# A change to a kernel

A Trainium2 kernel in raw Bass for eight cores. Each change is traced through the code before it is run; then its result is given, and at the end why.

## The inputs

From the reference program:

~~~python
D_MODEL = 1024
BATCH = 1
SEQ = 2048
DEPTH = 1
N_MEM = 256
GLA_HEADS = 4
GLA_DK = D_MODEL // 16
GLA_DV = D_MODEL // 8
GLA_RANK = 16
GLA_GATE_NORM = 16.0
GLA_CHUNK = 64
SB_HEADS = 4
SB_DH = D_MODEL // 16
SB_BLOCK = 128
SB_GROUPS = 8
MEM_HEADS = 4
MEM_DH = D_MODEL // 16
GLA_QK_W = GLA_HEADS * GLA_DK
GLA_V_W = GLA_HEADS * GLA_DV
SB_W = SB_HEADS * SB_DH
MEM_W = MEM_HEADS * MEM_DH
D_MIX = GLA_V_W + SB_W + MEM_W
SPLIT_NAMES = ("gla_q", "gla_k", "gla_v", "gla_gate", "gla_alpha",
               "sb_q", "sb_k", "sb_v", "sb_gate", "mem_q", "mem_gate")
SPLIT_SIZES = (GLA_QK_W, GLA_QK_W, GLA_V_W, GLA_V_W, GLA_RANK,
               SB_W, SB_W, SB_W, SB_W, MEM_W, MEM_W)
D_IN = 3088
ALPHA = (2.0 * DEPTH) ** 0.25
BETA = (8.0 * DEPTH) ** -0.25
LN_EPS = 1e-5
RMS_EPS = 1e-6
kernel_name = "gla_stickbreaking_memxattn_deepnorm_hybrid"
_drawn_inputs = setup_inputs
def setup_inputs(seed: int = 0) -> dict:
    key = jax.random.key(seed)
    ks = jax.random.split(key, 10)
    x = jax.random.normal(ks[0], (BATCH, SEQ, D_MODEL), jnp.float32)
    mem = jax.random.normal(ks[1], (BATCH, N_MEM, D_MODEL), jnp.float32)
    col_scale = np.full((D_IN,), D_MODEL ** -0.5, np.float32)
    off = 0
    for name, n in zip(SPLIT_NAMES, SPLIT_SIZES):
        if name in ("gla_v", "sb_v"):
            col_scale[off:off + n] *= BETA
        off += n
    w_in = jax.random.normal(ks[2], (DEPTH, D_MODEL, D_IN), jnp.float32) * jnp.asarray(col_scale)
    w_alpha2 = jax.random.normal(ks[3], (DEPTH, GLA_RANK, GLA_QK_W), jnp.float32) * GLA_RANK ** -0.5
    b_alpha = 0.1 * jax.random.normal(ks[4], (DEPTH, GLA_QK_W), jnp.float32)
    gla_norm_w = 1.0 + 0.02 * jax.random.normal(ks[5], (DEPTH, GLA_DV), jnp.float32)
    mkv_scale = np.concatenate([np.full((MEM_W,), D_MODEL ** -0.5, np.float32),
                                np.full((MEM_W,), D_MODEL ** -0.5 * BETA, np.float32)])
    w_mem_kv = jax.random.normal(ks[6], (DEPTH, D_MODEL, 2 * MEM_W), jnp.float32) * jnp.asarray(mkv_scale)
    w_out = jax.random.normal(ks[7], (DEPTH, D_MIX, D_MODEL), jnp.float32) * (D_MIX ** -0.5 * BETA)
    ln_g = 1.0 + 0.02 * jax.random.normal(ks[8], (DEPTH, D_MODEL), jnp.float32)
    ln_b = 0.02 * jax.random.normal(ks[9], (DEPTH, D_MODEL), jnp.float32)
    return {"x": x, "mem": mem, "w_in": w_in, "w_alpha2": w_alpha2, "b_alpha": b_alpha,
            "gla_norm_w": gla_norm_w, "w_mem_kv": w_mem_kv, "w_out": w_out,
            "ln_g": ln_g, "ln_b": ln_b}
def setup_inputs(seed=0):
    import zlib
    import numpy as np
    out = dict(_drawn_inputs(seed))
    spreads = {}
    factors = {'mem': 6.657,
     'b_alpha': 6.255,
     'gla_norm_w': 43.02,
     'w_mem_kv': 5.744,
     'ln_g': 8.984,
     'ln_b': 8.555}
    for name, (base, spread) in spreads.items():
        noise = np.random.default_rng([zlib.crc32(name.encode()), seed]).standard_normal(out[name].shape)
        drawn = base * np.exp(spread * noise) if base else spread * noise
        out[name] = __import__('jax').numpy.asarray(drawn.astype(out[name].dtype))
    for name, factor in factors.items():
        out[name] = (out[name] * factor).astype(out[name].dtype)
    return out
~~~

## The kernel

This version passes the check below. Parts that the changes do not touch are left out, as marked.

~~~python
import concourse.bass as bass
from concourse import mybir
from concourse.alu_op_type import AluOpType as ALU
from contextlib import ExitStack
F32 = mybir.dt.float32
F32R = mybir.dt.float32r
I32 = mybir.dt.int32
AX = mybir.AxisListType
ACT = mybir.ActivationFunctionType
CORES = 8
P = 128
T = 2048
D = 1024
KC = D // P
OWN = T // CORES
TILES = OWN // P
NPAIR = T // OWN
NPRE = NPAIR - 1
BANK = 512
N_MEM = 256
GLA_H, DK, DV, RANK = 4, 64, 128, 16
SB_H, DH = 4, 64
MEM_H = 4
PAIRS = GLA_H // 2
W = PAIRS * P
# ... lines 26 to 35 left out
LEVELS = [64, 32, 16, 8, 4, 2, 1]
NL = len(LEVELS)
NF = NL + 2
TO_END, FROM_START = NL, NL + 1
# ... lines 40 to 45 stand in the diff
RAW = KC // 2 * VKA
def load_table(nc, table):
    nc.scalar.add_instruction(mybir.InstLoadActFuncSet(name=nc.get_next_instruction_name(), ins=[], outs=[],
                                                       act_func_set_id=table))
# ... lines 50 to 60 stand in the diff
    place = {"ga": "x1", "gk": "va", "gq": "vb", "mq": "x1", "km": "va", "vm": "vb", "sq": "x1", "gv0": "x0"}
    reader = {"mq": "ga", "km": "gk", "vm": "gq", "sq": "mq", "wvka0": "km", "gv0": "vm", "wvka1": "vm", "next": "sq"}
# ... lines 63 to 74 stand in the diff
        ga_raw = sb("ga_raw", [P, KC * RANK])
        qk = sb("qk", [P, TILES, 2 * W])
        third_raw = sb("third_raw", [P, RAW])
        mq_pad = [w[:, 0].rearrange("p k c -> p (k c)").rearrange("p (h t) -> p h t", t=OWN) for w in wk]
# ... lines 79 to 85 stand in the diff
        unit = sb("unit", [P, P])
        gsum = logit
# ... lines 88 to 96 left out
        kd_ps = bank[:, 1, 0:W]
        mo_ps = bank[:, 1, :].rearrange("p (s c) -> p s c", s=TILES)
# ... lines 99 to 105 stand in the diff
        pads_set, mask_step, att_set, spread_set, unit_set = (sem(n) for n in (
            "pads_set", "mask_step", "att_set", "spread_set", "unit_set"))
# ... lines 108 to 115 stand in the diff
            "s_ready", "max_done", "top_done", "exp_done", "pt_ready", "pt_done", "mo_ready", "inv_done", "mo_read"))
        block = ctx.enter_context(nc.Block())
        BY_ACT = ("mq", "km", "sq")
# ... lines 119 to 122 left out
        def places(name):
            at = place[name]
            if at[0] == "x":
                return [flat(x[:, int(at[1])]) for x in (x_hi, x_lo)]
            n = "ab".index(at[1])
            return [flat(w[:, n * KC // 2:(n + 1) * KC // 2, :])[:, 0:2 * D] for w in wvka]
        def split_done(name):
            return (split_pool, BY_POOL.index(name) + 1) if name in BY_POOL else (split, BY_DVE.index(name) + 1)
        def raw_of(n):
            return x_raw[:, n % RS, :] if n % RS < 2 else third_raw[:, :]
        def parts(name):
# ... lines 134 to 142 stand in the diff
            if name == "wk":
                return raw[:, 0:2 * D], *(w[:, :, :, :].rearrange("p a k c -> p (a k c)") for w in wk)
            if name.startswith("wvka"):
                n = int(name[4:])
                return raw, *(flat(w[:, n * KC // 2:(n + 1) * KC // 2, :]) for w in wvka)
            return raw[:, 0:2 * D], *places(name)
# ... lines 149 to 158 left out
        def head_rows(h):
            return slice(h % 2 * DK, h % 2 * DK + DK)
        @block.sync
        def _(sp):
# ... lines 163 to 179 stand in the diff
                    sp.wait_ge(*split_done(LOADS[n - RS]))
                sp.dma_start(raw_of(n)[:, 0:dram[name].shape[-1]], dram[name]).then_inc(loaded[n % RS], 16)
        @block.gpsimd
        def _(pool):
            nc.gpsimd.memset(places("ga")[0][:, 0:KC * P].bitcast(F32), 0.0).then_inc(pads_set, 1)
# ... lines 185 to 190 left out
            nc.gpsimd.memset(ident[:], 0.0).then_inc(made, 1)
# ... lines 192 to 195 left out
            nc.gpsimd.affine_select(out=ident[:], in_=ident[:], compare_op=ALU.not_equal, fill=1.0, base=0,
                                    pattern=[[-1, P]], channel_multiplier=1).then_inc(made, 1)
            nc.gpsimd.affine_select(out=later[:], in_=later[:], compare_op=ALU.is_gt, fill=0.0, base=0,
# ... lines 199 to 218 stand in the diff
                    rows = slice(part * DH, (part + 1) * DH)
                    nc.gpsimd.tensor_copy(sel[rows, half, half * DH:(half + 1) * DH], ident[rows, rows]).then_inc(made, 1)
            pool.wait_ge(made, 10)
            for name in BY_POOL:
                pool.wait_ge(rounded, item_at[name] + 1)
                raw, hi, lo = parts(name)
                nc.gpsimd.tensor_tensor(lo, raw, hi.bitcast(F32), ALU.subtract).then_inc(split_pool, 1)
        @block.scalar
        def _(act):
            load_table(nc, EXP_LN_SET)
            def round_item(name):
# ... lines 230 to 237 stand in the diff
                if name == "wk":
                    act.wait_ge(s_ready, TILES)
                if name in reader:
                    act.wait_ge(acc_ready, unit_at[reader[name]] + 1)
                raw, hi, _ = parts(name)
                nc.scalar.activation(hi, raw, ACT.Copy).then_inc(rounded, 1)
            def take(name):
                act.wait_ge(acc_ready, unit_at[name] + 1)
                acc = of_unit(name)
                if name == "km":
                    last = nc.scalar.activation(km[0], acc, ACT.Copy)
                else:
                    to = q_both if name == "sq" else mq_pad[0]
                    for half in range(2):
                        rows = slice(half * DH, (half + 1) * DH)
                        last = nc.scalar.activation(to[rows, half::2, :], acc[rows], ACT.Copy)
                last.then_inc(act_taken, 1)
            def softplus():
                view = soft[:, :, :].rearrange("p a t -> p (a t)")
                act.wait_ge(logit_taken, 1)
                nc.scalar.activation(view, logit[:, :, :].rearrange("p a t -> p (a t)"), ACT.Abs).then_inc(abs_taken, 1)
# ... lines 259 to 285 left out
            def spread_queries(s):
                act.wait_ge(m_done, s + 1)
# ... lines 288 to 291 left out
                for l, c in enumerate(LEVELS):
# ... lines 293 to 297 left out
                    if l % 2 or l == NL - 1:
                        last.then_inc(spread_done, 1)
            for q in range(XQ):
# ... lines 301 to 310 stand in the diff
            round_item("mq")
            take_g(0)
# ... lines 313 to 320 stand in the diff
            spread_queries(0)
            round_item("sq")
            take("km")
# ... lines 324 to 327 left out
            nc.scalar.activation(kd[:, :], kd_ps, ACT.Copy).then_inc(natural, 1)
# ... lines 329 to 338 left out
        def _(dve):
            def split_item(name):
                dve.wait_ge(rounded, item_at[name] + 1)
                raw, hi, lo = parts(name)
                nc.vector.tensor_tensor(lo, raw, hi.bitcast(F32), ALU.subtract).then_inc(split, 1)
            def take(name):
                acc = of_unit(name)
                if name in BY_ACT:
                    dve.wait_ge(act_taken, act_count(name))
                else:
                    dve.wait_ge(acc_ready, unit_at[name] + 1)
                if name in ("sq", "mq"):
                    hi, lo = (q_both, q_both) if name == "sq" else mq_pad
                    for half in range(2):
                        rows = slice(half * DH, (half + 1) * DH)
                        to = slice((1 - half) * DH, (2 - half) * DH) if name == "sq" else rows
                        last = nc.vector.tensor_tensor(lo[to, half::2, :], acc[rows], hi[rows, half::2, :].bitcast(F32),
                                                       ALU.subtract)
                elif name == "km":
                    last = nc.vector.tensor_tensor(km[1], acc, km[0].bitcast(F32), ALU.subtract)
                elif name in ("gk", "gq"):
                    at = 0 if name == "gk" else W
                    for a in range(2):
                        last = nc.vector.tensor_copy(qk[:, :, at + a * P:at + (a + 1) * P],
                                                     acc[:, a, :].rearrange("p (s t) -> p s t", t=P))
                elif name == "vm":
                    last = nc.vector.tensor_copy(vm, acc)
                elif name == "ga":
                    last = nc.vector.tensor_copy(low[:, :], acc[0:2 * RANK, 0, :])
                else:
                    last = nc.vector.tensor_copy(gv[:, :, 0:2 * P], acc)
                last.then_inc(evacuated, 1)
# ... lines 371 to 385 left out
            def multiply(s):
                dve.wait_ge(fac_done, s + 1)
                dve.wait_ge(evacuated, unit_at["gq"] + 1)
                for l, c in enumerate(LEVELS):
                    view = blocks(fac[:, s, l, :], c)
# ... lines 391 to 395 left out
                nc.vector.tensor_tensor(qs[:, s, :], qk[:, s, W:2 * W], fac[:, s, FROM_START, :], ALU.mult).then_inc(m_done, 1)
            def overlay(s, first, end):
                dve.wait_ge(made, 6)
                dve.wait_ge(att_set, 1)
                dve.wait_ge(mask_step, 1 + 2 * NL)
                for l in range(first, end):
                    if l:
                        dve.wait_ge(overlaid, s * (NL + 1) + l)
                    dve.wait_ge(lev_ready, 5 * s + l // 2 + 1 if l < NL else 5 * s + 5)
                    if l == NL:
                        ins_ = nc.vector.copy_predicated(
                            att[:, s], ident[:, :].bitcast(I32).rearrange("p (h t) -> p h t", h=1).to_broadcast([P, GLA_H, P]),
                            kq_ps.rearrange("p (h t) -> p h t", t=P))
                    else:
# ... lines 410 to 416 stand in the diff
            for q in range(XQ):
# ... lines 418 to 435 stand in the diff
            dve.wait_ge(la_done, 1)
            dve.wait_ge(unit_set, 1)
            for s in range(TILES):
                for a in range(PAIRS):
                    cols = slice(s * P, (s + 1) * P)
# ... lines 441 to 459 stand in the diff
            maxima(1)
            overlay(1, 0, 4)
            take_memory(0)
            take("gv0")
            overlay(1, 4, NL + 1)
            split_item("next")
# ... lines 466 to 474 stand in the diff
                acc, at = units_ps[u % NB], MEM if name in ("km", "vm") else X_OWN
                if name == "sk":
                    whi, wlo = (w[:, :, :, :].rearrange("p a k c -> p (a k c)") for w in wk)
                elif name != "sv":
                    whi, wlo = places(name)
# ... lines 480 to 490 stand in the diff
                            if name == "sv":
                                ws = (w[:, k, 0:HW] for w in wvka)
                            else:
                                ws = (w[:, k * 2 * P:(k + 1) * 2 * P] for w in (whi, wlo))
                            for n, (w, x) in enumerate(three_passes(*ws, x_hi[:, at, k], x_lo[:, at, k])):
                                last = nc.tensor.matmul(acc[:, i * 2 * P:(i + 1) * 2 * P], x[:, i * P:(i + 1) * P], w,
# ... lines 497 to 504 stand in the diff
                                last = nc.tensor.matmul(acc[:, a * OWN:(a + 1) * OWN], w, x,
                                                        start=(k == 0 and n == 0), stop=(k == KC - 1 and n == 2))
                last.then_inc(acc_ready, 1)
            def logits():
                pe.wait_ge(dec_loaded, 48)
                pe.wait_ge(evacuated, unit_at["ga"] + 1)
                for a in range(PAIRS):
                    last = nc.tensor.matmul(logit_ps[:, a * OWN:(a + 1) * OWN], w2[:, a * P:(a + 1) * P], low[:, :],
                                            start=True, stop=True)
                last.then_inc(logit_ready, 1)
            def scores(s):
                pe.wait_ge(evacuated, unit_at["km"] + 1)
# ... lines 517 to 540 left out
            def level_bank(s, b):
                pe.wait_ge(spread_done, 4 * s + b + 1)
                if 4 * s + b >= 2:
                    before, of = divmod(4 * s + b - 2, 4)
                    pe.wait_ge(overlaid, before * (NL + 1) + min(2 * of + 2, NL))
                for l in range(2 * b, min(2 * b + 2, NL)):
                    for a in range(PAIRS):
                        at = (l % 2) * W + a * P
# ... lines 549 to 551 left out
            def keys_queries(s):
                if s:
                    pe.wait_ge(overlaid, s * (NL + 1))
# ... lines 555 to 562 left out
            def turn_keys():
                pe.wait_ge(made, 6)
                pe.wait_ge(m_done, 1)
# ... lines 566 to 575 stand in the diff
            scores(0)
            level_bank(0, 0)
# ... lines 578 to 596 left out
def stick_prefix(nc, ins, x_hi, x_lo, x_raw, wk, wvka, q_both, v_ps, kt_ps, ident, k_all, ga_all, o_sb, gate):
    NUNIT = NPAIR * SB_H
    SIG, PROD = 2, 3
    RS = 2
    NG = len(GATE_COLS)
# ... lines 602 to 604 left out
    with ExitStack() as ctx:
        sb = lambda n, s, d=F32: ctx.enter_context(nc.sbuf_tensor(n, s, d))
        ps = lambda n, s: ctx.enter_context(nc.psum_tensor(n, s, F32))
        sem = lambda n: ctx.enter_context(nc.semaphore(n))
# ... lines 609 to 617 left out
        loaded = [sem(f"pre_loaded{s}") for s in range(RS)]
        gw_rounded, gw_split, gate_ready, gate_sig, gate_taken = (sem(n) for n in (
            "gw_rounded", "gw_split", "gate_ready", "gate_sig", "gate_taken"))
        x_rounded, x_split = sem("pre_x_rounded"), sem("pre_x_split")
# ... lines 622 to 889 left out
            def run(todo, first, end):
                for n in range(first, min(end, len(todo))):
                    out, a, b, start, stop, wait, signal = todo[n]
                    if wait and wait[1]:
                        pe.wait_ge(*wait)
                    last = nc.tensor.matmul(out, a, b, start=start, stop=stop)
                    if signal:
                        last.then_inc(signal, 1)
# ... lines 898 to 957 left out
def gla_prefix(nc, ins, x_hi, x_lo, x_words, wk, k_all, ga_all, ident, later, ones, sel, state, gate, gv, mem_out, o_sb, w_raw, loads):
    with ExitStack() as ctx:
        sb = lambda n, s, d=F32: ctx.enter_context(nc.sbuf_tensor(n, s, d))
        ps = lambda n, s: ctx.enter_context(nc.psum_tensor(n, s, F32))
        sem = lambda n: ctx.enter_context(nc.semaphore(n))
# ... lines 963 to 971 left out
        x_hi, x_lo = by_token(x_hi), by_token(x_lo)
        low_t = sb("low_t", [STACK, NPRE * OWN], F32R)
        w2_raw, w2 = sb("w2_raw", [STACK, GLA_H * DK]), sb("w2_parts", [STACK, GLA_H * DK], F32R)
# ... lines 975 to 989 left out
        logit_ready, abs_done, exp_done, ln_done, la_done = (sem(n) for n in (
# ... lines 991 to 993 left out
        x_rounded, x_split, m_done = sem("xn_rounded"), sem("xn_split"), sem("gm_done")
        mt_taken = [sem("mt_taken_act"), sem("mt_taken_dve")]
        later_loaded = sem("later_loaded")
# ... lines 997 to 1004 stand in the diff
        def summed(p):
            return 2 * p + 1 + 2 * max(p - 1, 0)
        def low_columns(b):
            cols = slice(b * BANK, min((b + 1) * BANK, NPRE * OWN))
            return cols, mt[0:RANK].rearrange("p k c -> p (k c)")[:, cols]
        @block.sync
        def _(sp):
            sp.dma_start(w2_raw[:, :], ins["w_decay"]).then_inc(w2_loaded, 16)
            for p in range(NPRE):
                if p >= 3:
                    sp.wait_ge(x_split, 2 * (p - 2))
                if p:
                    sp.dma_start(x_raw[p % 2], ins["x_pre"][p]).then_inc(x_loaded[p % 2], 16)
                with nc.allow_non_contiguous_dma(reason="128 weights, once"):
                    for place, src in loads[p:p + 1] if p < NPRE - 1 else loads[p:]:
                        sp.dma_start(place, src).then_inc(later_loaded, 16)
            sp.wait_ge(kd_done, K_READ)
            sp.dma_start(wv_raw[0], ins["w_gv"][0]).then_inc(wv_loaded, 16)
            sp.wait_ge(x_split, 2 * (NPRE - 2))
            sp.dma_start(wv_raw[1], ins["w_gv"][1]).then_inc(wv_loaded, 16)
# ... lines 1025 to 1130 left out
        def _(dve):
# ... lines 1132 to 1165 left out
            def gate_ahead(signal, first, ps, order):
                dve.wait_ge(signal, 1)
                parts, view = ps.rearrange(order, s=TILES), gate[:, :, first:first + 2, :]
# ... lines 1169 to 1178 left out
            nc.vector.tensor_copy(gv[:, :, 2 * P:4 * P], v1_ps).then_inc(v1_taken, 1)
            log_decay(2)
            for p in range(NPRE):
# ... lines 1182 to 1190 left out
                if p + 2 < NPRE:
                    split_la(p + 2)
# ... lines 1193 to 1199 stand in the diff
                nc.vector.tensor_tensor(lo[:, n], w_raw[:, k], hi[:, n].bitcast(F32), ALU.subtract).then_inc(w_split, 1)
            dve.wait_ge(m_done, NPRE)
# ... lines 1202 to 1204 left out
            for half in range(2):
                rows = slice(half * DK, (half + 1) * DK)
                nc.vector.tensor_copy(state[rows, 0, :, :], s_ps[rows, :, half * DV:(half + 1) * DV]).then_inc(s_done, 1)
# ... lines 1208 to 1210 left out
        def _(pe):
# ... lines 1212 to 1216 left out
            def logits(p):
                pe.wait_ge(low_done, p // 2 + 1)
                if p == 0:
                    pe.wait_ge(w2_split, 1)
                if p >= 2:
                    pe.wait_ge(la_done, p - 1)
                for i in range(2):
                    at = (2 * p + i) * P
                    last = nc.tensor.matmul(logit[:, p % 2, i * W:(i + 1) * W], low_t[:, at:at + P], w2[:, :],
                                            start=True, stop=True)
                last.then_inc(logit_ready, 1)
# ... lines 1228 to 1314 left out
def subtract_references(nc, fac, n):
    g = fac[:, n, FROM_START, :]
    for l, c in enumerate(LEVELS):
        gm = g.rearrange("p (n h c) -> p n h c", h=2, c=c)[:, :, 0:1, c - 1:c].rearrange("p n a b -> p n (a b)")
        view = lambda ap: ap.rearrange("p (n c) -> p n c", c=2 * c)
        nc.gpsimd.tensor_tensor(view(fac[:, n, l, :]), view(g), gm.to_broadcast([P, W // (2 * c), 2 * c]), ALU.subtract)
# ... lines 1321 to 1327 stand in the diff
    EARLY = len(W_EARLY)
    BY_DVE = 6
    with ExitStack() as ctx:
        sb = lambda n, s, d=F32: ctx.enter_context(nc.sbuf_tensor(n, s, d))
        sem = lambda n: ctx.enter_context(nc.semaphore(n))
# ... lines 1333 to 1356 left out
        w_rounded, w_split = sem("wo_rounded"), [sem("wo_split_dve"), sem("wo_split_pool")]
        consts_set = sem("consts_set")
# ... lines 1359 to 1367 stand in the diff
            hi, lo = w_parts(k)
            return engine.tensor_tensor(lo, w_raw[:, k, :], hi.bitcast(F32), ALU.subtract)
# ... lines 1370 to 1372 left out
        def _(pool):
# ... lines 1374 to 1377 left out
            pool.wait_ge(scaled, 1)
            nc.gpsimd.tensor_tensor(y[:, 0, :], y[:, 0, :], ln_c[:, :], ALU.add).then_inc(shifted, 1)
        @block.scalar
        def _(act):
            def round_w(first, end):
                for k in W_ORDER[first:end]:
                    nc.scalar.activation(w_parts(k)[0], w_raw[:, k, :], ACT.Copy).then_inc(w_rounded, 1)
# ... lines 1385 to 1554 left out
def hybrid_layer(nc, ins, out):
    with ExitStack() as ctx:
# ... lines 1557 to 1562 stand in the diff
        qs = sb("qs", [P, TILES, W])
        att = sb("att", [P, TILES, GLA_H, P])
        kd, end_decay = sb("kd", [P, W]), sb("end_decay", [P, PAIRS])
        mem_out = sb("mem_out", [P, TILES, HW])
        o_sb = sb("o_sb", [P, SB_H, OWN])
        state = sb("state", [P, TILES, PAIRS, DV])
        k_all, ga_all = sb("k_all", [P, NPRE, 2, HW]), sb("ga_all", [P, NPRE, 2, RANK])
        x_raw = sb("x_raw", [P, 2, RAW])
        x_hi, x_lo = two(ctx, "x", [P, X_OWN + 1, KC, OWN])
        wk = two(ctx, "wk", [P, 2, KC, P])
# ... lines 1573 to 1578 left out
        w_raw, x_own = sb("wo_raw", [P, KC, D]), sb("x_own", [P, TILES, D])
        nw, ln_w, ln_c = sb("nw", [P, 1]), sb("ln_w", [P, D]), sb("ln_c", [P, D])
        quarter = KC // 4
        loads = [(x_own[:, :, :], ins["x_own"]),
                 *((w_raw[:, k:k + quarter], ins["w_out"][:, k:k + quarter]) for k in (4, 6, 0, 2)),
# ... lines 1584 to 1590 stand in the diff
    hybrid_layer(nc, ins, out)
    return nc
def lay_out(inputs):
    import numpy as np
    a = {name: np.asarray(v) for name, v in inputs.items()}
    w_in, x, mem, w_kv = a["w_in"][0], a["x"][0], a["mem"][0], a["w_mem_kv"][0]
    rows = lambda w: w.reshape(KC, P, -1).transpose(1, 0, 2)
    chunks = lambda w: w.reshape(KC, P, 2, P).transpose(1, 2, 0, 3).reshape(P, 2 * D)
    cols = lambda at, n: w_in[:, at:at + n]
    vka = np.concatenate([cols(SV, HW), cols(GK, HW), cols(GA, RANK)], axis=1)
    w_decay = np.zeros((STACK, GLA_H * DK), a["w_alpha2"].dtype)
    for row in (0, LO_ROW, HALF):
# ... lines 1603 to 1611 stand in the diff
        "w_ga": rows(cols(GA, RANK)).reshape(P, KC * RANK),
        "w_k": chunks(cols(SK, HW)),
# ... lines 1614 to 1633 left out
~~~

## The check

Each version is built for the chip and then run in the instruction-level simulator with its race detector on. The run must end, and the outputs must be finite and agree with the reference within bounds. A version can fail by a data race, a semaphore race, a deadlock, NaN or inf, wrong values, a read of memory that it has not written, or a refusal by the build. The simulator fills memory that was never written with NaN and refuses most reads of bytes that still belong to an earlier tile.

## Change 1, to the kernel above

~~~diff
--- before.py
+++ after.py
@@ -40,6 +40,7 @@
 D_COLS = {"mq": MQ, "gk": GK, "gq": GQ, "sq": SQ}
 GATE_COLS = [GG, GG + 2 * P, SG, MG]
 X_OWN = 2
+XQ = 4
 HALF, LO_ROW, BIAS_ROW = P // 2, 2 * RANK, 3 * RANK
 STACK = HALF + BIAS_ROW + 1
 W_EARLY = (GLA_H, GLA_H + 1)
@@ -50,11 +51,11 @@
 def three_passes(hi, lo, x_hi, x_lo):
     return ((hi, x_hi), (hi, x_lo), (lo, x_hi))
 def project_own(nc, ins, ident, later, ones, sel, x_hi, x_lo, x_raw, wk, wvka, q_both, gate, gv, qs, att, kd, end_decay, mem_out, o_sb, state, scratch, units_ps):
-    UNITS = ["ga", "gk", "gq", "mq", "km", "vm", "sq", "gv0", "sv", "sk"]
-    ITEMS = ["ga", "gk0", "gk1", "gq0", "gq1", "mq", "mem", "km", "vm", "sq", "wvka0", "gv0", "wvka1", "wk", "next"]
+    UNITS = ["gk", "ga", "gq", "mq", "km", "vm", "sq", "gv0", "sv", "sk"]
+    ITEMS = ["gk0", "gk1", "gk2", "gk3", "ga", "gq0", "gq1", "mq", "mem", "km", "vm", "sq", "wvka0", "gv0", "wvka1", "wk", "next"]
     BY_POOL = ["wvka0", "wvka1", "wk"]
     BY_DVE = [name for name in ITEMS if name not in BY_POOL]
-    HALVED = ("gk", "gq")
+    PIECES = {"gk": 4, "gq": 2}
     MEM = 0
     unit_at = {name: n for n, name in enumerate(UNITS)}
     item_at = {name: n for n, name in enumerate(ITEMS)}
@@ -63,12 +64,13 @@
     dram = {"mem": ins["memT"].rearrange("p k t -> p (k t)"), "next": ins["xT"][1].rearrange("p k t -> p (k t)"),
             "km": ins["w_mem"][0], "vm": ins["w_mem"][1], "wk": ins["w_k"]}
     dram |= {name: ins["w_own"][n] for n, name in enumerate(D_COLS)}
-    dram |= {f"{name}{n}": dram[name][:, n * D:(n + 1) * D] for name in HALVED for n in range(2)}
+    dram |= {f"{name}{n}": dram[name][:, n * 2 * D // count:(n + 1) * 2 * D // count]
+             for name, count in PIECES.items() for n in range(count)}
     dram |= {"gv0": ins["w_gv"][0]} | {f"wvka{n}": ins["w_vka"][n] for n in range(2)}
-    LOADS = ["x"] + [name for name in ITEMS[1:] if name not in ("gk0", "gq0")]
+    LAST_PIECES = [f"{name}{count - 1}" for name, count in PIECES.items()]
+    LOADS = ["x", *LAST_PIECES, *ITEMS[ITEMS.index("mq"):]]
     RS = 3
     NB = 2
-    XQ = 4
     with ExitStack() as ctx:
         sb = lambda n, s, d=F32: ctx.enter_context(nc.sbuf_tensor(n, s, d))
         sem = lambda n: ctx.enter_context(nc.semaphore(n))
@@ -79,7 +81,7 @@
         km = [w[:, 1, 0:KC // 2].rearrange("p k c -> p (k c)").rearrange("p (a t) -> p a t", t=N_MEM) for w in wk]
         vm = state[:, :, :, :].rearrange("p s a d -> p s (a d)")
         low = sb("low", [2 * RANK, OWN])
-        level_mask = sb("level_mask", [P, NL, GLA_H * P // 2])
+        level_mask = sb("level_mask", [P, NL, P // 2])
         w2 = sb("w2", [2 * RANK, GLA_H * DK])
         b2 = sb("b2", [P, PAIRS])
         logit, soft = o_sb[:, 0:PAIRS, :], o_sb[:, PAIRS:2 * PAIRS, :]
@@ -99,7 +101,8 @@
         lev_ps = lambda b: bank[:, 2 + b % 2, :]
         wide_ps = bank[:, 4:6, :]
         x_loaded, x_rounded, x_split = [sem(f"own_x_loaded{q}") for q in range(XQ)], sem("own_x_rounded"), sem("own_x_split")
-        ga_loaded, dec_loaded, half_loaded = sem("ga_loaded"), sem("dec_loaded"), [sem(f"{name}_half_loaded") for name in HALVED]
+        ga_loaded, dec_loaded = sem("ga_loaded"), sem("dec_loaded")
+        piece_loaded = {f"{name}{n}": sem(f"{name}{n}_loaded") for name, count in PIECES.items() for n in range(count - 1)}
         loaded = [sem(f"own_loaded{s}") for s in range(RS)]
         rounded, split, split_pool = sem("own_rounded"), sem("own_split"), sem("own_split_pool")
         made = sem("constants_made")
@@ -108,8 +111,8 @@
         acc_ready, act_taken, evacuated = sem("own_acc_ready"), sem("own_act_taken"), sem("own_evacuated")
         logit_ready, logit_taken, abs_taken, soft_exp, log_done, la_done, summed = (sem(n) for n in (
             "own_logit_ready", "logit_taken", "abs_taken", "soft_exp", "log_done", "own_la_done", "summed"))
-        g_copied, diffs, abs_done, fac_done, m_done, decay_taken = (sem(n) for n in (
-            "g_copied", "diffs", "abs2_done", "fac_done", "m_done", "decay_taken"))
+        g_copied, diffs, abs_done, fac_done, m_done = (sem(n) for n in (
+            "g_copied", "diffs", "abs2_done", "fac_done", "m_done"))
         spread_done, lev_ready, even_done, overlaid, turned, natural = (sem(n) for n in (
             "spread_done", "lev_ready", "even_done", "overlaid", "turned", "natural"))
         s_ready, max_done, top_done, exp_done, pt_ready, pt_done, mo_ready, inv_done, mo_read = (sem(n) for n in (
@@ -134,9 +137,11 @@
             if name == "ga":
                 view = places(name)[0][:, 0:KC * P].rearrange("p (k c) -> p k c", c=P)
                 return ga_raw[:, :].rearrange("p (k c) -> p k c", c=RANK), view[:, :, 0:RANK], view[:, :, RANK:2 * RANK]
-            if name[:-1] in HALVED:
+            if name[:-1] in PIECES:
                 unit_, n = name[:-1], int(name[-1])
-                return [words[:, n * D:(n + 1) * D] for words in (raw_of(LOADS.index(unit_ + "1")), *places(unit_))]
+                size = 2 * D // PIECES[unit_]
+                raw = raw_of(LOADS.index(f"{unit_}{PIECES[unit_] - 1}"))
+                return [words[:, n * size:(n + 1) * size] for words in (raw, *places(unit_))]
             raw = raw_of(LOADS.index(name))
             if name in ("mem", "next"):
                 return raw[:, 0:2 * D], *(flat(x[:, MEM if name == "mem" else 1]) for x in (x_hi, x_lo))
@@ -163,17 +168,15 @@
             for q in range(XQ):
                 _, raw = x_quarter(q)
                 sp.dma_start(raw, ins["xT"][0, :, q * KC // XQ:(q + 1) * KC // XQ]).then_inc(x_loaded[q], 16)
-                if q == 0:
-                    sp.dma_start(ga_raw[:, :], ins["w_ga"]).then_inc(ga_loaded, 16)
-            for n, unit_ in enumerate(HALVED):
-                for name, signal in ((unit_ + "0", half_loaded[n]), (unit_ + "1", loaded[1 + n])):
-                    sp.dma_start(parts(name)[0], dram[name]).then_inc(signal, 16)
-                if n == 0:
-                    for part in range(2):
-                        sp.dma_start(w2[part * RANK:(part + 1) * RANK, :], ins["w_alpha2"]).then_inc(dec_loaded, 16)
-                    with nc.allow_non_contiguous_dma(reason="256 biases, once"):
-                        sp.dma_start(b2[:, :], ins["b_alpha"].rearrange("o (a p) -> p (o a)", p=P)).then_inc(dec_loaded, 16)
-            for n, name in list(enumerate(LOADS))[1 + len(HALVED):]:
+                sp.dma_start(parts(f"gk{q}")[0], dram[f"gk{q}"]).then_inc(piece_loaded[f"gk{q}"] if q < XQ - 1 else loaded[1], 16)
+            sp.dma_start(ga_raw[:, :], ins["w_ga"]).then_inc(ga_loaded, 16)
+            for part in range(2):
+                sp.dma_start(w2[part * RANK:(part + 1) * RANK, :], ins["w_alpha2"]).then_inc(dec_loaded, 16)
+            with nc.allow_non_contiguous_dma(reason="256 biases, once"):
+                sp.dma_start(b2[:, :], ins["b_alpha"].rearrange("o (a p) -> p (o a)", p=P)).then_inc(dec_loaded, 16)
+            sp.dma_start(parts("gq0")[0], dram["gq0"]).then_inc(piece_loaded["gq0"], 16)
+            sp.dma_start(parts("gq1")[0], dram["gq1"]).then_inc(loaded[2], 16)
+            for n, name in list(enumerate(LOADS))[1 + len(LAST_PIECES):]:
                 if n == RS:
                     sp.wait_ge(x_split, XQ)
                 elif n > RS:
@@ -199,20 +202,21 @@
                                     pattern=[[-1, P]], channel_multiplier=1).then_inc(made, 1)
             nc.gpsimd.memset(level_mask[:, :, :], 1.0).then_inc(mask_step, 1)
             nc.gpsimd.memset(spread, 0.0).then_inc(spread_set, 1)
+            for l, c in enumerate(LEVELS):
+                for n, (base, sign) in enumerate(((0, 1), (c - 1, -1))):
+                    view = level_mask[:, l, :].rearrange("p (b r) -> p b r", r=c)
+                    pool.wait_ge(mask_step, 1 + 2 * l + n)
+                    nc.gpsimd.affine_select(out=view, in_=view, compare_op=ALU.is_ge, fill=0.0, base=base,
+                                            pattern=[[-2 * c * sign, P // (2 * c)], [0, c]],
+                                            channel_multiplier=sign).then_inc(mask_step, 1)
             def references(s):
                 pool.wait_ge(g_copied, s + 1)
                 subtract_references(nc, fac, s).then_inc(diffs, 1)
             references(0)
             references(1)
             nc.gpsimd.memset(att[:, :, :, :], 0.0).then_inc(att_set, 1)
-            for l, c in enumerate(LEVELS):
-                for n, (base, sign) in enumerate(((0, 1), (c - 1, -1))):
-                    view = level_mask[:, l, :].rearrange("p (h b r) -> p h b r", h=GLA_H, r=c)
-                    pool.wait_ge(mask_step, 1 + 2 * l + n)
-                    nc.gpsimd.affine_select(out=view, in_=view, compare_op=ALU.is_ge, fill=0.0, base=base,
-                                            pattern=[[0, GLA_H], [-2 * c * sign, P // (2 * c)], [0, c]],
-                                            channel_multiplier=sign).then_inc(mask_step, 1)
-            pool.wait_ge(mask_step, 1 + 2 * NL)
+            pool.wait_ge(diffs, TILES)
+            pool.wait_ge(att_set, 1)
             pool.wait_ge(made, 6)
             for half in range(2):
                 for part in range(2):
@@ -230,8 +234,8 @@
                 if name == "ga":
                     act.wait_ge(pads_set, 1)
                     act.wait_ge(ga_loaded, 16)
-                elif name[:-1] in HALVED and name[-1] == "0":
-                    act.wait_ge(half_loaded[HALVED.index(name[:-1])], 16)
+                elif name in piece_loaded:
+                    act.wait_ge(piece_loaded[name], 16)
                 else:
                     n = LOADS.index(name)
                     act.wait_ge(loaded[n % RS], (n // RS + (n % RS > 0)) * 16)
@@ -301,10 +305,8 @@
                 act.wait_ge(x_loaded[q], 16)
                 (hi,), raw = x_quarter(q, x_hi)
                 nc.scalar.activation(hi, raw, ACT.Copy).then_inc(x_rounded, 1)
-                if q == 0:
-                    round_item("ga")
-            round_item("gk0")
-            round_item("gk1")
+                round_item(f"gk{q}")
+            round_item("ga")
             round_item("gq0")
             round_item("gq1")
             softplus()
@@ -313,8 +315,8 @@
             take_g(1)
             round_item("mem")
             round_item("km")
+            round_item("vm")
             factors(0)
-            round_item("vm")
             factors(1)
             act.wait_ge(pads_set, 5)
             take("mq")
@@ -410,7 +412,7 @@
                         c, shape = LEVELS[l], "p (h b r) -> p h b r"
                         ins_ = nc.vector.copy_predicated(
                             att[:, s].rearrange("p h (b u r) -> p h b u r", u=2, r=c)[:, :, :, 1, :],
-                            level_mask[:, l, :].bitcast(I32).rearrange(shape, h=GLA_H, r=c),
+                            level_mask[:, l, :].bitcast(I32).rearrange(shape, h=1, r=c).to_broadcast([P, GLA_H, P // (2 * c), c]),
                             lev_ps(l // 2)[:, (l % 2) * W:(l % 2 + 1) * W].rearrange(shape, h=GLA_H, r=c))
                     ins_.then_inc(overlaid, 1)
             nc.vector.memset(unit[:, :], 1.0).then_inc(unit_set, 1)
@@ -418,18 +420,17 @@
                 dve.wait_ge(x_rounded, q + 1)
                 (hi, lo), raw = x_quarter(q, x_hi, x_lo)
                 nc.vector.tensor_tensor(lo, raw, hi.bitcast(F32), ALU.subtract).then_inc(x_split, 1)
-                if q == 0:
-                    split_item("ga")
-            split_item("gk0")
+                split_item(f"gk{q}")
+            split_item("ga")
+            split_item("gq0")
+            take("gk")
             take("ga")
-            split_item("gk1")
+            split_item("gq1")
             dve.wait_ge(dec_loaded, 48)
             dve.wait_ge(logit_ready, 1)
             for a in range(PAIRS):
                 last = nc.vector.tensor_scalar(logit[:, a, :], logit_ps[:, a * OWN:(a + 1) * OWN], b2[:, a:a + 1], None, ALU.add)
             last.then_inc(logit_taken, 1)
-            split_item("gq0")
-            split_item("gq1")
             dve.wait_ge(log_done, 1)
             nc.vector.scalar_tensor_tensor(soft[:, :, :], logit[:, :, :], 0.0, soft[:, :, :], ALU.min, ALU.subtract
                                            ).then_inc(la_done, 1)
@@ -441,19 +442,18 @@
                     nc.vector.tensor_tensor_scan(gsum[:, a, cols], unit[:, :], soft[:, a, cols], 0.0, ALU.mult, ALU.add
                                                  ).then_inc(summed, 1)
             split_item("mq")
-            take("gk")
             split_item("mem")
             split_item("km")
             take("gq")
+            split_item("vm")
             multiply(0)
-            split_item("vm")
             take("mq")
             take("km")
             split_item("sq")
             maxima(0)
+            overlay(0, 0, 4)
+            split_item("gv0")
             multiply(1)
-            split_item("gv0")
-            overlay(0, 0, 4)
             take("vm")
             overlay(0, 4, NL + 1)
             take("sq")
@@ -466,9 +466,9 @@
             take_memory(1)
         @block.tensor
         def _(pe):
-            def run(name):
+            def run(name, between=None):
                 u = unit_at[name]
-                for item in {"gk": ("gk0",), "gq": ("gq0",), "sv": ("wvka0", "wvka1"), "sk": ("wk",)}.get(name, (name,)):
+                for item in {"gk": (), "gq": ("gq0",), "sv": ("wvka0", "wvka1"), "sk": ("wk",)}.get(name, (name,)):
                     pe.wait_ge(*split_done(item))
                 if u >= NB:
                     pe.wait_ge(evacuated, u - NB + 1)
@@ -480,11 +480,18 @@
                 if name == "ga":
                     w = whi[:, 0:KC * P].rearrange("p (k c) -> p k c", c=P)
                     for k in range(KC):
-                        if k % (KC // XQ) == 0:
-                            pe.wait_ge(x_split, k // (KC // XQ) + 1)
                         for x in (x_hi, x_lo):
                             last = nc.tensor.matmul(acc[:, 0:OWN], w[:, k, :], x[:, at, k, :],
                                                     start=(k == 0 and x is x_hi), stop=(k == KC - 1 and x is x_lo))
+                elif name == "gk":
+                    for q in range(XQ):
+                        pe.wait_ge(x_split, q + 1)
+                        pe.wait_ge(*split_done(f"gk{q}"))
+                        for a, n in ((a, n) for a in range(2) for n in range(KC // XQ)):
+                            k, cols = q * KC // XQ + n, slice(((q * 2 + a) * KC // XQ + n) * P, ((q * 2 + a) * KC // XQ + n + 1) * P)
+                            for i, (w, x) in enumerate(three_passes(whi[:, cols], wlo[:, cols], x_hi[:, at, k], x_lo[:, at, k])):
+                                last = nc.tensor.matmul(acc[:, a * OWN:(a + 1) * OWN], w, x, start=(k == 0 and a == 0 and i == 0),
+                                                        stop=(k == KC - 1 and a == 1 and i == 2), skip_group_check=True)
                 elif name in ("vm", "gv0", "sv"):
                     for i in range(2):
                         for k in range(KC):
@@ -497,8 +504,10 @@
                                                         start=(k == 0 and n == 0), stop=(k == KC - 1 and n == 2))
                 else:
                     for a in range(2):
-                        if a and name in HALVED:
-                            pe.wait_ge(*split_done(name + "1"))
+                        if a and name == "gq":
+                            pe.wait_ge(*split_done("gq1"))
+                        if a and between:
+                            between()
                         for k in range(KC):
                             ws = (w[:, (a * KC + k) * P:(a * KC + k + 1) * P] for w in (whi, wlo))
                             for n, (w, x) in enumerate(three_passes(*ws, x_hi[:, at, k], x_lo[:, at, k])):
@@ -566,10 +575,9 @@
                 for a in range(PAIRS):
                     last = nc.tensor.transpose(kd_ps[:, a * P:(a + 1) * P], fac[:, 0, TO_END, a * P:(a + 1) * P], ident[:])
                 last.then_inc(turned, 1)
+            run("gk")
             run("ga")
-            logits()
-            run("gk")
-            run("gq")
+            run("gq", between=logits)
             run("mq")
             run("km")
             run("vm")
@@ -997,8 +1005,8 @@
         w_rounded, w_split = sem("wo_early_rounded"), sem("wo_early_split")
         s_ready, s_done = sem("gs_ready"), sem("gs_done")
         v1_ready, v1_taken = sem("v1_ready"), sem("v1_taken")
-        mem_turned, stick_summed, ahead_gated, ahead_rounded, ahead_split = (sem(n) for n in (
-            "mem_turned", "stick_summed", "ahead_gated", "ahead_rounded", "ahead_split"))
+        mem_turned, stick_summed, ahead_gated, ahead_rounded = (sem(n) for n in (
+            "mem_turned", "stick_summed", "ahead_gated", "ahead_rounded"))
         mem_ps, stick_ps = (mt[:, 2 * b:2 * b + 2, :].rearrange("p k c -> p (k c)").rearrange("p (a t) -> p a t", t=P) for b in (2, 3))
         v1_ps = s_ps[:, :, :].rearrange("p a c -> p (a c)").rearrange("p (i c) -> p i c", i=TILES)
         block = ctx.enter_context(nc.Block())
@@ -1193,7 +1201,7 @@
                 if p == 1:
                     dve.wait_ge(ahead_rounded, 1)
                     nc.vector.tensor_tensor(g_lo[:, :, GLA_H:KC], gate[:, :, GLA_H:KC], g_hi[:, :, GLA_H:KC].bitcast(F32),
-                                            ALU.subtract).then_inc(ahead_split, 1)
+                                            ALU.subtract)
             for n, k in enumerate(W_EARLY):
                 dve.wait_ge(w_rounded, n + 1)
                 hi, lo = early_parts(wk)
@@ -1321,7 +1329,7 @@
     view = lambda ap: ap.rearrange("p (n c) -> p n c", c=P)
     return nc.gpsimd.tensor_tensor(view(fac[:, n, TO_END, :]), view(g), view(g)[:, :, P - 1:P].to_broadcast([P, PAIRS, P]),
                                    ALU.subtract)
-def finish_own(nc, ident, gate, gv, qs, att, kd, end_decay, o_sb, state, x_hi, x_lo, wk, w_raw, x_own, nw, ln_w, ln_c, out):
+def finish_own(nc, ident, gate, gv, qs, att, kd, end_decay, o_sb, state, x_hi, x_lo, wk, w_raw, x_own, nw, ln_w, ln_c, out, out_stored):
     AHEAD = range(GLA_H, KC)
     BEHIND = range(GLA_H)
     W_ORDER = [*AHEAD, *BEHIND]
@@ -1359,9 +1367,9 @@
         o_even, o_ready, st_ready, st_done = sem("o_even"), sem("o_ready"), sem("st_ready"), sem("st_done")
         squared, mean_ln, rms_done, refined, o_read = (sem(n) for n in ("squared", "mean_ln", "rms_done", "rms_refined", "o_read"))
         mt_ready, gated_done, hi_done, lo_done = (sem(n) for n in ("mt_ready", "gated_done", "hi_done", "lo_done"))
-        y_ready, y_read, stats_done, aggregated, var_ln, rstd_done, dev_refined, scaled, weighted, shifted, final, out_stored = (
+        y_ready, y_read, stats_done, aggregated, var_ln, rstd_done, dev_refined, scaled, weighted, shifted, final = (
             sem(n) for n in ("y_ready", "y_read", "stats_done", "aggregated", "var_ln", "rstd_done", "dev_refined", "scaled",
-                             "weighted", "shifted", "final", "out_stored"))
+                             "weighted", "shifted", "final"))
         block = ctx.enter_context(nc.Block())
         HALVES = slice(0, D // 2), slice(D // 2, D)
         def split_weights(engine, k):
@@ -1557,6 +1565,7 @@
         tensor = lambda c, n, s, d=F32: c.enter_context(nc.sbuf_tensor(n, s, d))
         two = lambda c, n, s: [tensor(c, f"{n}_{part}", s, F32R) for part in ("hi", "lo")]
         sb = lambda n, s: tensor(ctx, n, s)
+        out_stored = ctx.enter_context(nc.semaphore("out_stored"))
         ident, later, ones, sel = sb("ident", [P, P]), sb("later", [P, P]), sb("ones", [P, P]), sb("sel", [P, 2, P])
         gate = sb("gate", [P, TILES, KC, P])
         gv = sb("gv", [P, TILES, GLA_H * DV])
@@ -1584,7 +1593,7 @@
                  (nw[:, :], ins["gla_norm_w"].rearrange("o (p a) -> p (o a)", a=1)),
                  (ln_w[:, :], ins["ln_g"][0].partition_broadcast(P)), (ln_c[:, :], ins["ln_b"][0].partition_broadcast(P))]
         gla_prefix(nc, ins, x_hi, x_lo, x_raw, wk, k_all, ga_all, ident, later, ones, sel, state, gate, gv, mem_out, o_sb, w_raw, loads)
-        finish_own(nc, ident, gate, gv, qs, att, kd, end_decay, o_sb, state, x_hi, x_lo, wk, w_raw, x_own, nw, ln_w, ln_c, out)
+        finish_own(nc, ident, gate, gv, qs, att, kd, end_decay, o_sb, state, x_hi, x_lo, wk, w_raw, x_own, nw, ln_w, ln_c, out, out_stored)
 def build_program(nc):
     ins = {name: nc.dram_tensor(f"in_{name}", shape, F32, kind="ExternalInput").ap() for name, shape in SHAPES.items()}
     out = nc.dram_tensor("out", (TILES, P, D), F32, kind="ExternalOutput").ap()
@@ -1603,9 +1612,12 @@
         w_decay[row:row + RANK] = a["w_alpha2"][0]
     for row in (BIAS_ROW, HALF + BIAS_ROW):
         w_decay[row] = a["b_alpha"][0]
+    def by_piece(w, count):
+        return w.reshape(P, 2, count, KC // count * P).transpose(0, 2, 1, 3).reshape(P, 2 * D)
     shared = {
         "w_decay": w_decay,
-        "w_own": np.stack([chunks(cols(c, 2 * P)) for c in D_COLS.values()]),
+        "w_own": np.stack([by_piece(chunks(cols(c, 2 * P)), XQ) if name == "gk" else chunks(cols(c, 2 * P))
+                           for name, c in D_COLS.items()]),
         "w_gate": np.stack([chunks(cols(c, 2 * P)) for c in GATE_COLS]),
         "w_mem": np.stack([chunks(w_kv[:, 0:HW]), rows(w_kv[:, HW:2 * HW]).reshape(P, 2 * D)]),
         "w_gv": np.stack([rows(cols(GV + n * 2 * P, 2 * P)).reshape(P, 2 * D) for n in range(2)]),
~~~

### Trace

1. The hunks in order.
- `XQ = 4` moves to module level.
- `UNITS` puts gk before ga. `ITEMS` has gk0..gk3 ahead of ga, and `PIECES` replaces `HALVED`.
- `LOADS` becomes x, gk3, gq1, then mq onwards.
- `level_mask` shrinks to `[P, NL, P // 2]`.
- `piece_loaded` replaces `half_loaded`, and `decay_taken` goes.
- `parts` computes piece sizes.
- The SP issue order changes.
- Pool builds masks before `references`. Its `mask_step` wait goes, and waits on `diffs` and `att_set` come in.
- ACT rounds gk pieces in the x loop, with vm before `factors(0)`.
- DVE gets a new order of splits, takes, `overlay` and `multiply`, and a broadcast mask.
- PE gets a new gk loop with one start flag, and `logits` runs inside gq.
- `ahead_split` goes, and `out_stored` moves to the outer context.
- `by_piece` lays out gk on the host.

2. Host layout. `chunks` gives [P, a, k, c]. `by_piece(w, 4)` reshapes to (P, 2, 4, 256) and swaps to (P, q, a, 256), where 256 is two k of 128. PE reads column `((q * 2 + a) * KC // XQ + n) * P`. For q=0,a=0,n=0 it is 0. For q=1,a=1,n=0 it is 6*128=768 = 512+256. For q=3,a=1,n=1 it is 15*128=1920, the last block of 2048. k is 2q+n. DRAM piece n is columns 512n..512n+511, and `size` is 512. gq keeps `chunks` with size 1024. The layouts agree.

3. Raw slots and load counts. `LOADS` is x0, gk3 1, gq1 2, mq 3, mem 4, km 5, vm 6, sq 7, wvka0 8, gv0 9, wvka1 10, wk 11, next 12. gk pieces share slot 1 in disjoint columns, and gq pieces share `third_raw`. gk3 raises `loaded[1]` to 16, and rounding it waits (0+1)*16. mem raises it to 32 only after `split_done("gk3")`, which implies the first 16. mq waits `loaded[0]` at 16, since x uses its own semaphores. km follows the split of gq1, and vm that of mq. Each piece before the last has its own semaphore, so no two DMAs in flight fill one count. Closed.

4. Do counted items keep their order? ACT rounds gk0..3, ga, gq0, gq1, mq, mem, km, vm, sq, which is the order of `ITEMS`. DVE splits gk0..3, ga, gq0, gq1, mq, mem, km, vm, sq, gv0, next, which is the order of `BY_DVE`. `evacuated` is raised gk 1, ga 2, gq 3, mq 4, km 5, vm 6, sq 7, in `UNITS` order.

5. Buffer reuse by `reader`. mq overwrites ga's x1 after `acc_ready` 2, and ga is unit 1. km overwrites va after `acc_ready` 1, when gk is done. vm overwrites vb after 3, when gq is done. PE matmuls complete in program order (the Trainium skill, TensorE), so each count covers its reader. Moving vm's rounding forward leaves that wait inside `round_item`.

6. Start of the PE queue: does it close a cycle? gk q waits `x_split` q+1 and split q+1. DVE makes these in the loop from ACT's matching pairs. ga waits split 5. gq waits split 6 and `evacuated` 1. DVE does split gq0, take gk, take ga, split gq1. Take ga needs `acc_ready` 2, which needs only split ga. Before a=1, PE waits split gq1 (7), then `logits` waits `dec_loaded` 48 and `evacuated` 2. All are reachable, and DVE then meets `logit_ready`. ACT has rounded gq1 before `softplus`. No cycle.

7. The gk accumulation. Start is set only at k=0,a=0,i=0. a=1 first writes columns 256..511 of the same 2 KiB bank at q=0. By the Trainium skill on PSUM, that start clears the bits of the whole bank, and a later matmul without it overwrites where the bit is clear. No second start falls between, so a=0's partial sums stay. The outputs cover all 128 partitions. `acc_ready` follows k=7,a=1,i=2. The sums are right.

8. Does `logits` inside gq touch a unit bank? The line defining `logit_ps` is left out. In the old order gk wrote units_ps[1] right after `logits` without waiting for `logit_taken`, and gq wrote units_ps[0] after `evacuated` 1 only. A `logit_ps` in either bank would have been overwritten there, so it lies elsewhere. Between gq's a=0 and a=1 no group is open: a=0 ended with stop, and a=1 has its own start.

9. ACT and DVE middle. Rounding vm needs load 6, which needs split mq. DVE does that after the scans, from a rounding ACT has already done. Then split mem, split km, take gq (`acc_ready` 3) and split vm all precede `multiply(0)`, which waits `fac_done` 1. ACT reaches `factors(0)` after rounding vm, which needs `acc_ready` 3 and not `multiply`. Pool's `references` need `g_copied` from `take_g`, earlier on ACT. No cycle.

10. Later DVE order: `maxima(0)`, `overlay(0, 0, 4)`, split gv0, `multiply(1)`. The overlay needs level banks 0 and 1, hence `spread_queries(0)`, which ACT issues before rounding sq, and DVE has already split sq. The PE lines after `level_bank(0, 0)` are left out. gv0's unit needs `evacuated` 6, given by take vm, which already followed this overlay, so it cannot precede level bank 1. Does split gv0 before `multiply(1)` deadlock? It would if ACT waited `m_done` 2 in `spread_queries(1)` before rounding gv0. Those ACT lines are left out, so this stays open without a printed fault.

11. Masks. For c=64 the view is [P,1,64] with pattern [[-128,1],[0,64]]. For c=1 it is [P,64,1] with [[-2,64],[0,1]]. The tests keep partitions 2cb..2cb+c-1, as before. The mask now broadcasts from [P,1,b,c] to [P,4,b,c], equal to the output's and data's shapes. The ident overlay already broadcasts over heads in the same way. The output has h step 128 and b step 2c, and no operand is written with more than three free dims. Every affine_select waits for its predecessor (1+2l+n), and DVE waits 1+14=15, the final count.

12. Pool without its `mask_step` wait. `sel` copies read ident under `made` 6 and touch no mask. Pool instructions do not bar one another across cores (the Trainium skill, GPSIMD), but the only mask reader is DVE, with its wait. The added `diffs` 2 and `att_set` 1 waits meet increments issued earlier on Pool. `references` wait for ACT, and ACT needs only pads before that.

13. Removed and moved semaphores. `decay_taken` has no printed use. `ahead_split` loses its one printed increment. Its product `g_lo` sits in the preceding `Block` to `finish_own`, and DVE issues further signalled instructions after it. `out_stored` is passed by argument into `finish_own`. The semaphore count grows by two at most. SBUF falls by 7*192*4 = 5376 bytes.

14. Weighing. Layout, counts, bank bits and buffer lifetimes close. The riskiest new access is gk's a=1 accumulation without its own start, closed by `start=(k == 0 and a == 0 and i == 0)` clearing the bank. The one residual risk is a deadlock from split gv0 ahead of `multiply(1)`, which hangs on lines left out. A pass is the forecast.

Verdict before the run: it passes the check (chance of passing: 82 in 100).

### Result

The version passed the check. It also gave the right result on a Trainium2 chip.

## Why change 1 passed

A near version failed with a data race:

~~~text
RaceCondition: Serialization hazard (Pool instruction with Q7 core 4 reading SBUF partitions 64-79 then Pool instruction with Q7 core 0 reading SBUF partitions 64-79): the earlier instruction is Pool instruction #48 and engine Pool is only synchronized with Pool instructions through #32 when the current instruction issues; two Q7 cores both reading, or both writing, the same 16 SBUF partitions at the same time can corrupt data and hang the Pool engine (seen on trn2 hardware). Make the Pool engine wait for the earlier instruction's completion before it issues the current one.
Earlier instruction:
[cut]
~~~

From that version to this one (the hunks that bear on the fault; 7 others are left out):

~~~diff
--- before.py
+++ after.py
@@ -216,5 +216,6 @@
             references(1)
             nc.gpsimd.memset(att[:, :, :, :], 0.0).then_inc(att_set, 1)
-            pool.wait_ge(mask_step, 1 + 2 * NL)
+            pool.wait_ge(diffs, TILES)
+            pool.wait_ge(att_set, 1)
             pool.wait_ge(made, 6)
             for half in range(2):
~~~

The place that could most easily have broken is Pool, just before the `sel` copies. Change 1 moves the mask loop ahead of `references(0)`, so a wait for `mask_step` 15 no longer covers the `references` subtractions.

Those subtractions read all 128 partitions from start 0, so core 4 reads 64-79. The `part` 1 copy reads `ident[rows, rows]` with rows starting at 64, so core 0 reads 64-79. The deciding rule comes from the message: two Q7 cores must not read the same 16 partitions at once, and Pool must wait for the earlier completion.

`pool.wait_ge(diffs, TILES)` supplies that wait, because the last subtraction of each `references` call increments `diffs`. `att_set` covers the `att` memset.

The near version kept `pool.wait_ge(mask_step, 1 + 2 * NL)`, and the message says Pool was synchronized only through #32. The pair is not named, but likely #32 is the last `affine_select`. Two `references` calls of 8 subtractions each then end at #48, and the later instruction is the first `part` 1 copy. In the kernel before the change the mask loop came last, so its final completion also covered the subtractions.

The trace in hindsight. The forecast was right, but step 12, the step on this place, missed what the new waits are for.
- Step 12: "the only mask reader is DVE" is false. All 14 `affine_select` calls of Pool's mask loop read the mask as `in_=view`.
- Step 12: "ACT needs only pads before that" is false as written. `round_item("mq")`, ahead of `take_g(0)`, waits for `acc_ready` 2. Of Pool's own signals, the printed ACT lines before that do wait only for the pads.
- Step 8: the old gq "after `evacuated` 1 only" is false. It also waited for the split of gq0, which DVE issued after `logit_taken`, so units_ps[0] was not excluded.

Step 8 rested on the left-out `logit_ps`, and step 10 on left-out ACT and PE lines. The pass settles step 10's deadlock doubt and shows no harmful overlap of `logit_ps` with gq's bank.

To carry over. When a block of Pool instructions moves away from the wait on its own counter, check what that wait still covers. Before a Pool instruction with a different start partition, recount which Q7 core reads and which writes each 16 partitions, and where a different core read what this one reads, or wrote what this one writes, require a completion wait or an explicit drain that covers the last such earlier instruction.
